# A change to a kernel

A Trainium2 kernel in Tile. Each change is traced through the code before it is run; then its result is given, and at the end why.

## The reference

~~~python
import numpy as np
def setup_inputs():
    batch, m, k, n = 16, 512, 512, 512
    return {
        "x": np.random.randn(batch, m, k).astype(np.float32),
        "weight": np.random.randn(k, n).astype(np.float32),
        "scale": np.float32(0.125),
        "mask": (np.triu(np.ones((m, n))) == 0).astype(np.float32),
    }
def reference(x: np.ndarray, weight: np.ndarray, scale: float,
              mask: np.ndarray) -> np.ndarray:
    y = scale * np.matmul(x, weight)
    y = np.where(mask == 1, y, -1e9)
    y_max = np.max(y, axis=-1, keepdims=True)
    y_exp = np.exp(y - y_max)
    return (y_exp / np.sum(y_exp, axis=-1, keepdims=True)).astype(np.float32)
import numpy as _np_drawn
_drawn = setup_inputs
def setup_inputs():
    _np_drawn.random.seed(199779177)
    return _drawn()
~~~

## The kernel

This version passes the check below.

~~~python
from contextlib import ExitStack
import concourse.bass as bass
import concourse.tile as tile
from concourse import bass_utils, mybir
from concourse._compat import with_exitstack
FP32 = mybir.dt.float32
BF16 = mybir.dt.bfloat16
AF = mybir.ActivationFunctionType
ALU = mybir.AluOpType
MASK_NEG = -512.0
P = 128
BUFS = 8
WARM = 12
LINE = 128
@with_exitstack
def kernel_body(
    ctx: ExitStack,
    tc: tile.TileContext,
    x: bass.AP,
    weight: bass.AP,
    scale: float,
    mask: bass.AP,
    out: bass.AP,
):
    nc = tc.nc
    B, M, K = x.shape
    K2, N = weight.shape
    assert K == K2 and N == 512 and K == 512 and M == 512 and B % 4 == 0
    KT = K // P
    T = 4
    E = 4
    Q = M // P
    U = B
    PASSES = U // BUFS
    x_r = x.rearrange("(c e) (q p t) k -> c q p e (t k)", e=E, q=Q, t=T)
    out_r = out.rearrange("(c e) (q p t) n -> c q p e (t n)", e=E, q=Q, t=T)
    section = ctx.enter_context(ExitStack())
    section.enter_context(tc.tile_critical(no_gpsimd_drain=True))
    def sbuf(name, shape, dtype):
        return ctx.enter_context(nc.sbuf_tensor(name, shape, dtype))[:]
    def psum(name, shape, dtype):
        return ctx.enter_context(nc.psum_tensor(name, shape, dtype))[:]
    s_end = nc.alloc_semaphore("s_end")
    sems = []
    def sem(name, *dims):
        if dims:
            return [sem(f"{name}{i}", *dims[1:]) for i in range(dims[0])]
        sems.append(nc.alloc_semaphore(name))
        return sems[-1]
    ident_bf = sbuf("ident_bf", [P, P], BF16)
    w_f32 = sbuf("w_f32", [P, KT, N], FP32)
    w_bf = sbuf("w_bf", [P, KT, N], BF16)
    diag_f32 = sbuf("diag_f32", [P, Q, P], FP32)
    diag_bf = sbuf("diag_bf", [P, Q, P], BF16)
    spread = sbuf("spread", [P, T, P], BF16)
    zeros = sbuf("zeros", [P, N], BF16)
    ots = [sbuf(f"ot{i}", [P, T, N], FP32) for i in range(BUFS)]
    xfs = [sbuf(f"xf{i}", [P, T, K], FP32) for i in range(BUFS)]
    xb = sbuf("xb", [P, T, K], BF16)
    xts = [sbuf(f"xt{i}", [P, KT, T, P], BF16) for i in range(2)]
    rsums = [sbuf(f"rsum{i}", [P, T], FP32) for i in range(BUFS)]
    rinvs = [sbuf(f"rinv{i}", [P, T], FP32) for i in range(BUFS)]
    pts = [psum(f"pt{i}", [P, 2, T, P], BF16) for i in range(2)]
    pys = [psum(f"py{t}", [P, N], FP32) for t in range(T)]
    idle = psum("idle", [P, N], FP32)
    s_issued = sem("s_issued")
    s_x = sem("s_x", BUFS)
    s_o = sem("s_o", BUFS)
    s_mask = sem("s_mask", Q)
    s_w, s_wbf, s_zero, s_fill = sem("s_w"), sem("s_wbf"), sem("s_zero"), sem("s_fill")
    s_ident, s_spread, s_diag, s_pool = sem("s_ident"), sem("s_spread"), sem("s_diag"), sem("s_pool")
    s_cast = sem("s_cast", Q)
    s_pta, s_ptb = sem("s_pta", Q), sem("s_ptb", Q)
    s_eva, s_evv = sem("s_eva", Q), sem("s_evv", Q)
    s_py = sem("s_py", Q, T)
    s_exp = sem("s_exp", Q, T)
    s_inv, s_mul = sem("s_inv", BUFS), sem("s_mul", BUFS)
    s_norm = sem("s_norm")
    def quarter(u):
        return Q - 1 - u % Q
    def load(u):
        b = u % BUFS
        nc.sync.dma_start(xfs[b].rearrange("p t k -> p (t k)"), x_r[u // Q, quarter(u)]).then_inc(s_x[b], 16)
    def load_mask(q):
        r = slice(q * P, (q + 1) * P)
        nc.sync.dma_start(diag_f32[:, q], mask[r, r]).then_inc(s_mask[q], 16)
    load(0)
    nc.sync.dma_start(w_f32, weight.rearrange("(p kt) n -> p kt n", kt=KT)).then_inc(s_w, 16)
    load_mask(3)
    load(1)
    load(2)
    load(3)
    load_mask(2)
    load(4)
    load_mask(1)
    load(5)
    load_mask(0)
    load(6)
    load(7)
    nc.sync.wait_ge(s_fill, 1)
    for u in range(U):
        b = u % BUFS
        nc.sync.wait_ge(s_norm, u + 1)
        nc.sync.dma_start(out_r[u // Q, quarter(u)], ots[b].rearrange("p t n -> p (t n)")).then_inc(
            s_o[b] if u + BUFS < U else s_end, 16
        )
        if u + BUFS < U:
            load(u + BUFS)
    nc.sync.sem_inc(s_issued, 1)
    steps = 0
    def pool_step(ins):
        nonlocal steps
        ins.then_inc(s_pool, 1)
        steps += 1
        nc.gpsimd.wait_ge(s_pool, steps)
    def fill(b):
        NC = (quarter(b) + 1) * P
        if NC < N:
            pool_step(nc.gpsimd.memset(ots[b][:, :, NC:], 0.0))
        if NC == P:
            pool_step(nc.gpsimd.memset(ots[b][0:E, 0, NC:], 1.0 / N))
    pool_step(nc.gpsimd.memset(ident_bf, 0.0))
    nc.gpsimd.affine_select(
        out=ident_bf,
        in_=ident_bf,
        compare_op=ALU.not_equal,
        fill=1.0,
        base=0,
        pattern=[[-1, P]],
        channel_multiplier=1,
    ).then_inc(s_ident, 1)
    for s in (s_eva[Q - 1], s_evv[Q - 1], *s_exp[Q - 2], *s_exp[Q - 1]):
        nc.gpsimd.sem_inc(s, 1)
    for s in s_o:
        nc.gpsimd.sem_inc(s, 16)
    for b in range(BUFS // 2):
        fill(b)
    for j in range(Q):
        q = quarter(j)
        nc.gpsimd.wait_ge(s_mask[q], 16)
        pool_step(
            nc.gpsimd.tensor_scalar(
                out=diag_bf[:, q],
                in0=diag_f32[:, q],
                scalar1=-MASK_NEG,
                scalar2=MASK_NEG,
                op0=ALU.mult,
                op1=ALU.add,
            )
        )
        nc.gpsimd.sem_inc(s_diag, 1)
        if j == 0:
            for b in range(BUFS // 2, BUFS):
                fill(b)
            nc.gpsimd.sem_inc(s_fill, 1)
    nc.gpsimd.wait_ge(s_issued, 1)
    nums = sorted(s.num for s in sems)
    assert nums == list(range(nums[0], nums[0] + len(nums)))
    nc.gpsimd.sem_clear(range(nums[0], nums[0] + len(nums)))
    vector = nc.vector
    def cast(u, k, m):
        vector.wait_ge(s_x[u % BUFS], m * 16)
        vector.tensor_copy(xb, xfs[u % BUFS]).then_inc(s_cast[u % Q], 1)
    def evict_v(u, k):
        vector.wait_ge(s_ptb[u % Q], k)
        vector.tensor_copy(xts[u % 2][:, 2:4], pts[1]).then_inc(s_evv[u % Q], 1)
    def normalise(u, k, m):
        b, j = u % BUFS, u % Q
        NC = (quarter(u) + 1) * P
        ot = ots[b][:, :, :NC]
        vector.wait_ge(s_exp[j][T - 1], k + 1 if j >= Q - 2 else k)
        vector.reciprocal(rinvs[b], rsums[b]).then_inc(s_inv[b], 1)
        vector.wait_ge(s_inv[b], m)
        mul = vector.tensor_tensor(
            out=ot, in0=ot, in1=rinvs[b].unsqueeze(2).to_broadcast([P, T, NC]), op=ALU.mult
        )
        if NC == P:
            mul.then_inc(s_mul[b], 1)
            vector.wait_ge(s_mul[b], m)
            vector.memset(ots[b][0:E, 0, :NC], 1.0 / N).then_inc(s_norm, 1)
        else:
            mul.then_inc(s_norm, 1)
    vector.addr_align(LINE, max_nops=0)
    vector.memset(zeros, 0.0).then_inc(s_zero, 1)
    cast(0, 1, 1)
    evict_v(0, 1)
    vector.wait_ge(s_w, 16)
    vector.tensor_copy(w_bf[:, 0:2], w_f32[:, 0:2]).then_inc(s_wbf, 1)
    cast(1, 1, 1)
    evict_v(1, 1)
    cast(2, 1, 1)
    with vector.Fori(1, PASSES + 1) as m:
        ks = [m * 2 + (i - 1) for i in range(3)]
        ks.append(None)
        for j in range(BUFS):
            def ahead():
                evict_v(j + 2, ks[(j + 2) // Q])
                if j + 3 < BUFS:
                    cast(j + 3, None, m)
            def far():
                if j + 2 >= BUFS:
                    evict_v(j + 2, ks[(j + 2) // Q])
                cast(j + 3, None, m + 1)
            if j + 2 < BUFS:
                ahead()
            if j + 3 >= BUFS:
                with vector.If(m < PASSES):
                    far()
            normalise(j, ks[j // Q], m)
    scalar = nc.scalar
    def evict_s(u, k):
        scalar.wait_ge(s_pta[u % Q], k)
        scalar.copy(xts[u % 2][:, 0:2], pts[0]).then_inc(s_eva[u % Q], 1)
    scalar.addr_align(LINE, max_nops=0)
    scalar.wait_ge(s_ident, 1)
    scalar.copy(
        spread.rearrange("k t (p e) -> k t p e", e=E),
        ident_bf.rearrange("k (p t) -> k t p", t=T).unsqueeze(3).to_broadcast([P, T, P // T, E]),
    ).then_inc(s_spread, 1)
    evict_s(0, 1)
    scalar.wait_ge(s_w, 16)
    scalar.copy(w_bf[:, 2:4], w_f32[:, 2:4]).then_inc(s_wbf, 1)
    with scalar.Fori(1, PASSES + 1) as m:
        ks = [m * 2 + (i - 1) for i in range(3)]
        for j in range(BUFS):
            if j + 1 < BUFS:
                evict_s(j + 1, ks[(j + 1) // Q])
            else:
                with scalar.If(m < PASSES):
                    evict_s(j + 1, ks[(j + 1) // Q])
            NC = (quarter(j) + 1) * P
            scalar.wait_ge(s_o[j], m * 16)
            for t in range(T):
                scalar.wait_ge(s_py[j % Q][t], ks[j // Q])
                scalar.activation(
                    out=ots[j][:, t, :NC],
                    in_=pys[t][:, :NC],
                    func=AF.Exp,
                    bias=0.0,
                    scale=float(scale),
                    accum_out=rsums[j][:, t : t + 1],
                ).then_inc(s_exp[j % Q][t], 1)
    tensor = nc.tensor
    def transpose(j, k):
        tensor.wait_ge(s_cast[j], k)
        tensor.wait_ge(s_eva[j - 1], k)
        tensor.wait_ge(s_evv[j - 1], k)
        for kt in range(KT):
            for t in range(T):
                last = tensor.transpose(
                    pts[kt // 2][:, kt % 2, t],
                    xb[:, t].rearrange("p (k kt) -> p kt k", kt=KT)[:, kt],
                    ident_bf,
                )
            if kt % 2:
                last.then_inc((s_pta, s_ptb)[kt // 2][j], 1)
    def multiply(j, k):
        q = quarter(j)
        NC = (q + 1) * P
        tensor.wait_ge(s_diag, j + 1)
        for t in range(T):
            tensor.wait_ge(s_exp[j - 1][t], k)
            for kt in range(KT):
                tensor.matmul(
                    pys[t][:, :NC],
                    lhsT=xts[j % 2][:, kt, t],
                    rhs=w_bf[:, kt, :NC],
                    start=(kt == 0),
                    stop=(kt == KT - 1),
                )
            tensor.matmul(
                pys[t][:, q * P : NC],
                lhsT=spread[:, t],
                rhs=diag_bf[:, q],
                start=False,
                stop=True,
                skip_group_check=True,
            ).then_inc(s_py[j][t], 1)
    def spin(n):
        with tensor.Fori(0, n // 4):
            for _ in range(4):
                tensor.matmul(idle, lhsT=zeros[:, :P], rhs=zeros, start=True, stop=True)
    with tensor.Fori(0, U // Q + 2) as k:
        with tensor.If(k > 0):
            with tensor.If(k < 2):
                tensor.wait_ge(s_zero, 1)
                spin(WARM)
                tensor.wait_ge(s_ident, 1)
            with tensor.If(k < U // Q + 1):
                transpose(0, k)
            with tensor.If(k > 1):
                tensor.wait_ge(s_eva[Q - 1], k)
                tensor.wait_ge(s_evv[Q - 1], k)
                multiply(Q - 1, k)
            with tensor.If(k < 2):
                spin(8)
                tensor.wait_ge(s_spread, 1)
                tensor.wait_ge(s_wbf, 2)
            with tensor.If(k < U // Q + 1):
                for j in range(1, Q):
                    transpose(j, k)
                    multiply(j - 1, k)
    section.close()
    with tc.tile_critical(no_gpsimd_drain=True):
        nc.sync.wait_ge(s_end, 16 * BUFS)
        nc.sync.sem_clear(s_end)
    nc.release_semaphore(s_end)
    for s in sems:
        nc.release_semaphore(s)
_INS = ['x', 'weight', 'scale', 'mask']
_OUTS = [((16, 512, 512), 'float32')]
_NUMBERS = {'scale': 0.125}
def kernel(**inputs):
    import numpy as _np
    import concourse.bacc as _bacc
    import concourse.tile as _tile
    from concourse import mybir as _mybir
    from concourse.bass_utils import run_bass_kernel_spmd as _run
    nc = _bacc.Bacc("TRN2", target_bir_lowering=False, num_devices=1)
    arrays, args = {}, []
    for name in _INS:
        if name in _NUMBERS:
            args.append(_NUMBERS[name])
            continue
        a = _np.ascontiguousarray(inputs[name])
        if a.dtype.kind in "iu":
            a = a.astype(_np.int64)
        arrays[f"in_{name}_dram"] = a
        args.append(nc.dram_tensor(f"in_{name}_dram", a.shape, _mybir.dt.from_np(a.dtype), kind="ExternalInput").ap())
    for i, (shape, dtype) in enumerate(_OUTS):
        dt = _mybir.dt.from_np(_np.dtype(dtype))
        args.append(nc.dram_tensor(f"out_{i}_dram", shape, dt, kind="ExternalOutput").ap())
    with _tile.TileContext(nc) as tc:
        kernel_body(tc, *args)
    r = _run(nc, [arrays], core_ids=[0])
    got = tuple(r.results[0][f"out_{i}_dram"] for i in range(len(_OUTS)))
    return got[0]
~~~

## The check

Each version is built for the chip and then run in the instruction-level simulator with its race detector on. The run must end, and the outputs must be finite and agree with the reference within bounds. A version can fail by a data race, a semaphore race, a deadlock, NaN or inf, wrong values, a read of memory that it has not written, or a refusal by the build. The simulator fills memory that was never written with NaN and refuses most reads of bytes that still belong to an earlier tile. Tile gives a tile its slot at its first write; tiles of one tag take their slots in the order in which the code first writes them, while other ready work may be reordered; a deadlock over slots is found when the kernel is built.

## Change 1, to the kernel above

~~~diff
--- before.py
+++ after.py
@@ -9,7 +9,8 @@
 ALU = mybir.AluOpType
 MASK_NEG = -512.0
 P = 128
-BUFS = 8
+X_BUFS = 11
+OUT_BUFS = 8
 WARM = 12
 LINE = 128
 @with_exitstack
@@ -31,7 +32,6 @@
     E = 4
     Q = M // P
     U = B
-    PASSES = U // BUFS
     x_r = x.rearrange("(c e) (q p t) k -> c q p e (t k)", e=E, q=Q, t=T)
     out_r = out.rearrange("(c e) (q p t) n -> c q p e (t n)", e=E, q=Q, t=T)
     section = ctx.enter_context(ExitStack())
@@ -54,18 +54,18 @@
     diag_bf = sbuf("diag_bf", [P, Q, P], BF16)
     spread = sbuf("spread", [P, T, P], BF16)
     zeros = sbuf("zeros", [P, N], BF16)
-    ots = [sbuf(f"ot{i}", [P, T, N], FP32) for i in range(BUFS)]
-    xfs = [sbuf(f"xf{i}", [P, T, K], FP32) for i in range(BUFS)]
+    ots = [sbuf(f"ot{i}", [P, T, N], FP32) for i in range(OUT_BUFS)]
+    xfs = [sbuf(f"xf{i}", [P, T, K], FP32) for i in range(X_BUFS)]
     xb = sbuf("xb", [P, T, K], BF16)
     xts = [sbuf(f"xt{i}", [P, KT, T, P], BF16) for i in range(2)]
-    rsums = [sbuf(f"rsum{i}", [P, T], FP32) for i in range(BUFS)]
-    rinvs = [sbuf(f"rinv{i}", [P, T], FP32) for i in range(BUFS)]
+    rsums = [sbuf(f"rsum{i}", [P, T], FP32) for i in range(OUT_BUFS)]
+    rinvs = [sbuf(f"rinv{i}", [P, T], FP32) for i in range(OUT_BUFS)]
     pts = [psum(f"pt{i}", [P, 2, T, P], BF16) for i in range(2)]
     pys = [psum(f"py{t}", [P, N], FP32) for t in range(T)]
     idle = psum("idle", [P, N], FP32)
     s_issued = sem("s_issued")
-    s_x = sem("s_x", BUFS)
-    s_o = sem("s_o", BUFS)
+    s_x = sem("s_x", X_BUFS)
+    s_o = sem("s_o", OUT_BUFS)
     s_mask = sem("s_mask", Q)
     s_w, s_wbf, s_zero, s_fill = sem("s_w"), sem("s_wbf"), sem("s_zero"), sem("s_fill")
     s_ident, s_spread, s_diag, s_pool = sem("s_ident"), sem("s_spread"), sem("s_diag"), sem("s_pool")
@@ -74,38 +74,37 @@
     s_eva, s_evv = sem("s_eva", Q), sem("s_evv", Q)
     s_py = sem("s_py", Q, T)
     s_exp = sem("s_exp", Q, T)
-    s_inv, s_mul = sem("s_inv", BUFS), sem("s_mul", BUFS)
-    s_norm = sem("s_norm")
+    s_own, s_norm = sem("s_own"), sem("s_norm")
     def quarter(u):
         return Q - 1 - u % Q
+    def nth(u):
+        return u // Q + 1
+    def right(b):
+        return ots[b][:, :, (quarter(b) + 1) * P :]
     def load(u):
-        b = u % BUFS
+        b = u % X_BUFS
         nc.sync.dma_start(xfs[b].rearrange("p t k -> p (t k)"), x_r[u // Q, quarter(u)]).then_inc(s_x[b], 16)
     def load_mask(q):
         r = slice(q * P, (q + 1) * P)
         nc.sync.dma_start(diag_f32[:, q], mask[r, r]).then_inc(s_mask[q], 16)
     load(0)
+    load(1)
     nc.sync.dma_start(w_f32, weight.rearrange("(p kt) n -> p kt n", kt=KT)).then_inc(s_w, 16)
     load_mask(3)
-    load(1)
     load(2)
-    load(3)
-    load_mask(2)
-    load(4)
-    load_mask(1)
-    load(5)
-    load_mask(0)
-    load(6)
-    load(7)
-    nc.sync.wait_ge(s_fill, 1)
+    for u in range(3, X_BUFS):
+        load(u)
+        if u < Q + 2:
+            load_mask(Q + 1 - u)
+    nc.sync.wait_ge(s_fill, 3)
     for u in range(U):
-        b = u % BUFS
+        b = u % OUT_BUFS
         nc.sync.wait_ge(s_norm, u + 1)
         nc.sync.dma_start(out_r[u // Q, quarter(u)], ots[b].rearrange("p t n -> p (t n)")).then_inc(
-            s_o[b] if u + BUFS < U else s_end, 16
+            s_o[b] if u + OUT_BUFS < U else s_end, 16
         )
-        if u + BUFS < U:
-            load(u + BUFS)
+        if u + X_BUFS < U:
+            load(u + X_BUFS)
     nc.sync.sem_inc(s_issued, 1)
     steps = 0
     def pool_step(ins):
@@ -113,12 +112,6 @@
         ins.then_inc(s_pool, 1)
         steps += 1
         nc.gpsimd.wait_ge(s_pool, steps)
-    def fill(b):
-        NC = (quarter(b) + 1) * P
-        if NC < N:
-            pool_step(nc.gpsimd.memset(ots[b][:, :, NC:], 0.0))
-        if NC == P:
-            pool_step(nc.gpsimd.memset(ots[b][0:E, 0, NC:], 1.0 / N))
     pool_step(nc.gpsimd.memset(ident_bf, 0.0))
     nc.gpsimd.affine_select(
         out=ident_bf,
@@ -131,115 +124,106 @@
     ).then_inc(s_ident, 1)
     for s in (s_eva[Q - 1], s_evv[Q - 1], *s_exp[Q - 2], *s_exp[Q - 1]):
         nc.gpsimd.sem_inc(s, 1)
-    for s in s_o:
-        nc.gpsimd.sem_inc(s, 16)
-    for b in range(BUFS // 2):
-        fill(b)
+    for b in range(1, Q):
+        pool_step(nc.gpsimd.memset(right(b), 0.0))
+    nc.gpsimd.sem_inc(s_fill, 1)
+    nc.gpsimd.wait_ge(s_fill, 2)
+    for b in range(Q - 1, OUT_BUFS, Q):
+        pool_step(nc.gpsimd.memset(right(b)[0:E, 0], 1.0 / N))
+    nc.gpsimd.sem_inc(s_fill, 1)
     for j in range(Q):
         q = quarter(j)
         nc.gpsimd.wait_ge(s_mask[q], 16)
-        pool_step(
-            nc.gpsimd.tensor_scalar(
-                out=diag_bf[:, q],
-                in0=diag_f32[:, q],
-                scalar1=-MASK_NEG,
-                scalar2=MASK_NEG,
-                op0=ALU.mult,
-                op1=ALU.add,
-            )
-        )
-        nc.gpsimd.sem_inc(s_diag, 1)
-        if j == 0:
-            for b in range(BUFS // 2, BUFS):
-                fill(b)
-            nc.gpsimd.sem_inc(s_fill, 1)
+        nc.gpsimd.tensor_scalar(
+            out=diag_bf[:, q],
+            in0=diag_f32[:, q],
+            scalar1=-MASK_NEG,
+            scalar2=MASK_NEG,
+            op0=ALU.mult,
+            op1=ALU.add,
+        ).then_inc(s_diag, 1)
     nc.gpsimd.wait_ge(s_issued, 1)
     nums = sorted(s.num for s in sems)
     assert nums == list(range(nums[0], nums[0] + len(nums)))
     nc.gpsimd.sem_clear(range(nums[0], nums[0] + len(nums)))
     vector = nc.vector
-    def cast(u, k, m):
-        vector.wait_ge(s_x[u % BUFS], m * 16)
-        vector.tensor_copy(xb, xfs[u % BUFS]).then_inc(s_cast[u % Q], 1)
-    def evict_v(u, k):
-        vector.wait_ge(s_ptb[u % Q], k)
+    def cast(u):
+        b = u % X_BUFS
+        vector.wait_ge(s_x[b], 16 * (u // X_BUFS + 1))
+        vector.tensor_copy(xb, xfs[b]).then_inc(s_cast[u % Q], 1)
+    def evict_v(u):
+        vector.wait_ge(s_ptb[u % Q], nth(u))
         vector.tensor_copy(xts[u % 2][:, 2:4], pts[1]).then_inc(s_evv[u % Q], 1)
-    def normalise(u, k, m):
-        b, j = u % BUFS, u % Q
+    def normalise(u):
+        b, j = u % OUT_BUFS, u % Q
         NC = (quarter(u) + 1) * P
         ot = ots[b][:, :, :NC]
-        vector.wait_ge(s_exp[j][T - 1], k + 1 if j >= Q - 2 else k)
-        vector.reciprocal(rinvs[b], rsums[b]).then_inc(s_inv[b], 1)
-        vector.wait_ge(s_inv[b], m)
+        vector.wait_ge(s_exp[j][T - 1], nth(u) + (j >= Q - 2))
+        vector.reciprocal(rinvs[b], rsums[b]).then_inc(s_own, 1)
+        vector.wait_ge(s_own, 2 * u + 1)
         mul = vector.tensor_tensor(
             out=ot, in0=ot, in1=rinvs[b].unsqueeze(2).to_broadcast([P, T, NC]), op=ALU.mult
         )
         if NC == P:
-            mul.then_inc(s_mul[b], 1)
-            vector.wait_ge(s_mul[b], m)
+            mul.then_inc(s_own, 1)
+            vector.wait_ge(s_own, 2 * u + 2)
             vector.memset(ots[b][0:E, 0, :NC], 1.0 / N).then_inc(s_norm, 1)
         else:
             mul.then_inc(s_norm, 1)
+            vector.sem_inc(s_own, 1)
     vector.addr_align(LINE, max_nops=0)
-    vector.memset(zeros, 0.0).then_inc(s_zero, 1)
-    cast(0, 1, 1)
-    evict_v(0, 1)
-    vector.wait_ge(s_w, 16)
-    vector.tensor_copy(w_bf[:, 0:2], w_f32[:, 0:2]).then_inc(s_wbf, 1)
-    cast(1, 1, 1)
-    evict_v(1, 1)
-    cast(2, 1, 1)
-    with vector.Fori(1, PASSES + 1) as m:
-        ks = [m * 2 + (i - 1) for i in range(3)]
-        ks.append(None)
-        for j in range(BUFS):
-            def ahead():
-                evict_v(j + 2, ks[(j + 2) // Q])
-                if j + 3 < BUFS:
-                    cast(j + 3, None, m)
-            def far():
-                if j + 2 >= BUFS:
-                    evict_v(j + 2, ks[(j + 2) // Q])
-                cast(j + 3, None, m + 1)
-            if j + 2 < BUFS:
-                ahead()
-            if j + 3 >= BUFS:
-                with vector.If(m < PASSES):
-                    far()
-            normalise(j, ks[j // Q], m)
+    with vector.Fori(0, 2) as n, vector.If(n > 0):
+        vector.memset(zeros, 0.0).then_inc(s_zero, 1)
+        cast(0)
+        evict_v(0)
+        cast(1)
+        evict_v(1)
+        vector.wait_ge(s_w, 16)
+        vector.tensor_copy(w_bf[:, 0:2], w_f32[:, 0:2]).then_inc(s_wbf, 1)
+        cast(2)
+        for u in range(U):
+            if u + 2 < U:
+                evict_v(u + 2)
+            if u + 3 < U:
+                cast(u + 3)
+            normalise(u)
     scalar = nc.scalar
-    def evict_s(u, k):
-        scalar.wait_ge(s_pta[u % Q], k)
+    def evict_s(u):
+        scalar.wait_ge(s_pta[u % Q], nth(u))
         scalar.copy(xts[u % 2][:, 0:2], pts[0]).then_inc(s_eva[u % Q], 1)
     scalar.addr_align(LINE, max_nops=0)
-    scalar.wait_ge(s_ident, 1)
-    scalar.copy(
-        spread.rearrange("k t (p e) -> k t p e", e=E),
-        ident_bf.rearrange("k (p t) -> k t p", t=T).unsqueeze(3).to_broadcast([P, T, P // T, E]),
-    ).then_inc(s_spread, 1)
-    evict_s(0, 1)
-    scalar.wait_ge(s_w, 16)
-    scalar.copy(w_bf[:, 2:4], w_f32[:, 2:4]).then_inc(s_wbf, 1)
-    with scalar.Fori(1, PASSES + 1) as m:
-        ks = [m * 2 + (i - 1) for i in range(3)]
-        for j in range(BUFS):
-            if j + 1 < BUFS:
-                evict_s(j + 1, ks[(j + 1) // Q])
-            else:
-                with scalar.If(m < PASSES):
-                    evict_s(j + 1, ks[(j + 1) // Q])
-            NC = (quarter(j) + 1) * P
-            scalar.wait_ge(s_o[j], m * 16)
+    with scalar.Fori(0, 2) as n, scalar.If(n > 0):
+        scalar.wait_ge(s_ident, 1)
+        scalar.copy(
+            spread.rearrange("k t (p e) -> k t p e", e=E),
+            ident_bf.rearrange("k (p t) -> k t p", t=T).unsqueeze(3).to_broadcast([P, T, P // T, E]),
+        ).then_inc(s_spread, 1)
+        scalar.wait_ge(s_zero, 1)
+        for b in range(Q + 1, OUT_BUFS):
+            NF = N - (quarter(b) + 1) * P
+            fill = scalar.copy(right(b), zeros[:, :NF].unsqueeze(1).to_broadcast([P, T, NF]))
+        fill.then_inc(s_fill, 1)
+        evict_s(0)
+        evict_s(1)
+        scalar.wait_ge(s_w, 16)
+        scalar.copy(w_bf[:, 2:4], w_f32[:, 2:4]).then_inc(s_wbf, 1)
+        for u in range(U):
+            b, j = u % OUT_BUFS, u % Q
+            NC = (quarter(u) + 1) * P
+            if 0 < u < U - 1:
+                evict_s(u + 1)
+            if u >= OUT_BUFS:
+                scalar.wait_ge(s_o[b], 16 * (u // OUT_BUFS))
             for t in range(T):
-                scalar.wait_ge(s_py[j % Q][t], ks[j // Q])
+                scalar.wait_ge(s_py[j][t], nth(u))
                 scalar.activation(
-                    out=ots[j][:, t, :NC],
+                    out=ots[b][:, t, :NC],
                     in_=pys[t][:, :NC],
                     func=AF.Exp,
                     bias=0.0,
                     scale=float(scale),
-                    accum_out=rsums[j][:, t : t + 1],
-                ).then_inc(s_exp[j % Q][t], 1)
+                    accum_out=rsums[b][:, t : t + 1],
+                ).then_inc(s_exp[j][t], 1)
     tensor = nc.tensor
     def transpose(j, k):
         tensor.wait_ge(s_cast[j], k)
@@ -302,7 +286,7 @@
                     multiply(j - 1, k)
     section.close()
     with tc.tile_critical(no_gpsimd_drain=True):
-        nc.sync.wait_ge(s_end, 16 * BUFS)
+        nc.sync.wait_ge(s_end, 16 * OUT_BUFS)
         nc.sync.sem_clear(s_end)
     nc.release_semaphore(s_end)
     for s in sems:
~~~

### Trace

**Step 1. Hunks in order.**
- Constants: `BUFS` becomes `X_BUFS = 11` and `OUT_BUFS = 8`, and `PASSES` goes.
- Allocations: `ots`, `rsums`, `rinvs` and `s_o` keep 8 slots. `xfs` and `s_x` go to 11.
- `s_inv[8]` and `s_mul[8]` give way to one `s_own`. Helpers `nth` and `right` are added.
- Sync: `load(1)` moves ahead of the weight, loads 3 to 10 and masks go into a loop, `s_fill` is awaited at 3, and reloads use `u + X_BUFS`.
- Pool: `fill` and the pre-increment of `s_o` go. Right-hand memsets cover b = 1..3, then the 1/N rows of b = 3 and 7. The diag `tensor_scalar` carries `s_diag` itself.
- Vector: unrolled over 16 units inside a two-trip `Fori` with `If(n > 0)`. The prologue order of evictions, casts and the `w_bf` copy changes.
- Scalar: same wrapper. It gains the fills of b = 5..7 from `zeros`, and its prologue order also changes.
- End: `s_end` is awaited at `16 * OUT_BUFS`. The tensor code is outside the diff. The last hunk's offset (302 to 286, -16) equals the offset after the previous hunk (-7, then 115 lines to 106), so no tensor line was altered.

**Step 2. Space.** `xfs` takes 11 x 8192 = 90112 B per partition and `ots` 65536. The others (`w_f32` 8192, `w_bf` 4096, `xb` 4096, `xts` 8192, diag 3072, `spread`, `zeros` and ident 2304, sums about 256) bring the total to about 185.9 kB. The Trainium skill's SBUF page gives about 208 KiB usable on trn2. It fits. Seventeen semaphores fewer or four more leaves a net reduction.

**Step 3. Input slots.** Do the x slots line up? Initial loads cover u = 0..10. The store loop issues `load(11)` at u = 0 up to `load(15)` at u = 4, into slots 0..4. `cast(11)` waits for 16 * (11 // 11 + 1) = 32 on `s_x[0]`, and `cast(5)` waits for 16. `load(11)` is issued after `s_norm` >= 1, and Vector runs `cast(0)` before `normalise(0)`, so the slot is already read. The masks in the loop are 2, 1, 0 for u = 3, 4, 5, and mask 3 comes earlier. All four arrive.

**Step 4. Output slots.** Is the first wait on `s_o` still right without the pre-increment? `if u >= OUT_BUFS: scalar.wait_ge(s_o[b], 16 * (u // OUT_BUFS))` asks for 16 for u = 8..15. The stores of u = 0..7 give exactly one 16 each. Stores 8..15 give `s_end` 128 = 16 * 8. The counts match.

**Step 5. Fill.** `s_fill` receives one increment from Pool after b = 1..3, one from Scalar on the b = 7 copy, and one from Pool after the 1/N memsets. Pool's `wait_ge(s_fill, 2)` needs the first two, and the third is behind that wait, so no other increment can stand in. Sync's 3 needs all. The b = 5 and 6 copies sit before the b = 7 copy on Scalar's strict FIFO. Shapes: NF is 128, 256 and 384, `right(b)` is [128, 4, NF], and the source is broadcast to the same. The source `zeros` is guarded by `scalar.wait_ge(s_zero, 1)`. b = 4 has quarter 3 and no right part. Exponentials write only `:NC`, disjoint from these columns.

**Step 6. `s_own`.** Unit 0: reciprocal makes 1, wait 1, then `sem_inc` makes 2. Unit 3 (NC = 128): 7, wait 7, multiply makes 8, wait 8. Unit 15: 31 and 32. Every wait requires every earlier increment. The trailing `sem_inc` may fire while the multiply is in flight, but nothing treats it as completion of the multiply. The last unit has NC = P, so no increment trails behind the final `s_norm`.

**Step 7. Diag.** The four `tensor_scalar` instructions write separate `diag_bf[:, q]` from DMA data and none reads another's result, so dropping the waits between them leaves no dependency across Q7 cores. `multiply(3, ...)` waits for `s_diag` 4, so all four are finished before `sem_clear`.

**Step 8. Vector's prologue against Tensor.** The changed order is `cast(0)`, `evict_v(0)`, `cast(1)`, `evict_v(1)`, `vector.wait_ge(s_w, 16)`, then the copy with `.then_inc(s_wbf, 1)`. Can `evict_v(1)` be reached and passed? It executes `vector.wait_ge(s_ptb[1], 1)`, and `s_ptb[1]` is raised only by the end of `transpose(1, 1)`.

Tensor, trip k = 0: everything is under `If(k > 0)`, so nothing runs. Trip k = 1: `s_zero` wait, warm-up spin, `s_ident` wait, and `transpose(0, 1)`, whose waits are `s_cast[0]` >= 1 (given by `cast(0)`) and `s_eva[3]`, `s_evv[3]` >= 1 (pre-incremented by Pool). It raises `s_pta[0]` and `s_ptb[0]`. The `k > 1` block is skipped. Then comes the `k < 2` block: `spin(8)`, `tensor.wait_ge(s_spread, 1)`, `tensor.wait_ge(s_wbf, 2)`. Only after it does `for j in range(1, Q): transpose(j, k)` begin.

So Tensor needs `s_wbf` = 2 before `transpose(1, 1)`. Vector adds its 1 only after `evict_v(1)`, which needs `transpose(1, 1)`. That is a cycle.

**Step 9. Is there another source for either count?** `s_wbf` is raised in two places only: Vector's copy of `w_bf[:, 0:2]` and Scalar's copy of `w_bf[:, 2:4]`, one each. Scalar now runs `evict_s(0)`, `evict_s(1)`, then the `s_w` wait and its copy. `evict_s(1)` waits for `s_pta[1]` >= 1, again from `transpose(1, 1)`. Both contributions are held back and `s_wbf` stays at 0. Pool's pre-increments touch `s_eva[3]`, `s_evv[3]`, `s_exp[2]` and `s_exp[3]`, not `s_pta` or `s_ptb`. In the earlier order, both weight copies stood before the eviction of unit 1, so Tensor's wait could be met.

**Step 10. The other engines at that point.** Pool finishes its fills and diag work and stops at `s_issued`. Sync stops at `s_norm` >= 1, because no unit reaches `normalise`. DMA timing does not matter: the weight may land at any time and neither copy is reached. The Fori/If wrappers still run the body once, at n = 1, and do not alter the order.

**Step 11. Weighing.** Steps 2 to 7 show no race, no stale read and no illegal operand ahead of this point. The wait cycle Tensor (`s_wbf` >= 2), Vector (`s_ptb[1]` >= 1) and Scalar (`s_pta[1]` >= 1) holds on every schedule and comes before the first multiply. The forecast is that the run does not end.

Verdict before the run: it deadlocks (chance of passing: 2 in 100).

### Result

The version deadlocked.

~~~text
DeadlockException: Deadlock detected!
simulate(): machine quiescent with 24 timeline(s) still parked — deadlock:
  core 0 I-149: parked on SemWait { wait: SyncWait { sync_type: semaphore, id: 101, ant_name: Some("s_issued"), wait_mode: sem_ge_imm, wait_value: Some(1), wait_reg: None }, receive_overhead_ns: 8 }
  core 0 I-166: parked on SemWait { wait: SyncWait { sync_type: semaphore, id: 142, ant_name: Some("s_ptb1"), wait_mode: sem_ge_imm, wait_value: Some(1), wait_reg: None }, receive_overhead_ns: 7 }
  core 0 I-330: parked on SemWait { wait: SyncWait { sync_type: semaphore, id: 138, ant_name: Some("s_pta1"), wait_mode: sem_ge_imm, wait_value: Some(1), wait_reg: None }, receive_overhead_ns: 8 }
[cut]
~~~

## Trying a fix

Steps 8 and 9 found it: I-166 waits for `s_ptb1` at 1 and I-330 for `s_pta1` at 1, both due from `transpose(1, 1)`, behind Tensor's `s_wbf` wait (its line is cut). I-149 is Pool at `s_issued`. Tensor must wait for weights only after that transpose.

~~~diff
--- before.py
+++ after.py
@@ -280,8 +280,10 @@
                 spin(8)
                 tensor.wait_ge(s_spread, 1)
-                tensor.wait_ge(s_wbf, 2)
             with tensor.If(k < U // Q + 1):
                 for j in range(1, Q):
                     transpose(j, k)
+                    if j == 1:
+                        with tensor.If(k < 2):
+                            tensor.wait_ge(s_wbf, 2)
                     multiply(j - 1, k)
     section.close()
~~~

`transpose(1, 1)` needs only `s_cast[1]`, `s_eva[0]` and `s_evv[0]`, all given before the evictions of unit 1. Those then pass, both weight copies run, and `s_wbf` reaches 2 before `multiply(0, 1)`, the first reader of `w_bf`. Counts and space are unchanged. The new risks are the deeper `If` and a fault the deadlock hid, such as the unspaced `s_diag` increments; recounting the later waits finds no second cycle. Chance of passing: 88 in 100.

The patched version passed the check.

The run confirms that the cycle is gone and that no hidden fault showed, `s_diag` included; the patched version was not run on a chip. The patch cures the fault, keeps every line of the change and the guard before `multiply(0, 1)`. "Tensor must wait for weights only after that transpose" is too strong: putting both `w_bf` copies ahead of the unit 1 evictions also breaks the cycle, giving up the new order.

## Why change 1 failed

The deciding rule comes from the code: each wait of the cycle needs an increment queued behind another of the waits. The earlier kernel had the same Tensor wait, but there both weight copies preceded the unit 1 evictions. The Trainium skill's page on debugging hangs lists unsatisfiable semaphore waits as a cause of hangs, so a chip would hang too (not run).

The trace in hindsight. Step 8 decided it, by following `evict_v(1)` to `s_ptb[1]` and then to Tensor's wait. Step 9 closed the other sources of the counts and added Scalar's half. The message confirms Vector's and Scalar's waits and Pool's stop at `s_issued` from Step 10.

Step 2 is false in "Seventeen semaphores fewer": `s_inv` and `s_mul` remove 16. The four added are three of `s_x` and `s_own`, so the net is 12 fewer. Its byte total recounts to 185856.

The pass of the patched version, which keeps the x slots, fills and `s_own`, supports Steps 3 to 7 in the simulator only. No step rested on left-out lines.

To carry over. When an engine's order changes, check for each increment moved behind a wait whether the increment that meets that wait needs the moved one first, directly or through the waits of other engines, at the counts of that trip.
